# A change to a kernel

A Trainium2 kernel in raw Bass. Each change is traced through the code before it is run; then its result is given, and at the end why.

## The inputs

From the reference program:

~~~python
D_MODEL = 2048
BATCH = 1
SEQ = 512
DEPTH = 1
D_MIX = D_MODEL
D_ATTN = D_MIX // 2
D_CONV = D_MIX - D_ATTN
ATTN_HEAD_DIM = 64
ATTN_VALUE_DIM = 2 * ATTN_HEAD_DIM
N_ATTN_HEADS = D_ATTN // ATTN_VALUE_DIM
QK_COLS = N_ATTN_HEADS * 2 * ATTN_HEAD_DIM
V_COLS = N_ATTN_HEADS * ATTN_VALUE_DIM
GLU_COLS = 2 * D_CONV
D_IN_PROJ = 2 * QK_COLS + V_COLS + GLU_COLS
CONV_WIDTH = 31
QUERY_BLOCK = 128
REL_BUCKETS = 32
REL_MAX_EXACT = REL_BUCKETS // 2
REL_MAX_DISTANCE = 128
PEER_HEADS = 8
PEER_N_KEYS = 128
PEER_N_EXPERTS = PEER_N_KEYS * PEER_N_KEYS
PEER_KEY_DIM = 256
PEER_HALF_DIM = PEER_KEY_DIM // 2
PEER_TOPK = 16
PEER_TOKEN_BLOCK = 128
LN_EPS = 1e-5
DEEPNORM_ALPHA = (2.0 * DEPTH) ** 0.25
DEEPNORM_BETA = (8.0 * DEPTH) ** -0.25
kernel_name = "hybrid_diffattn_conformer_peer_deepnorm"
_drawn_inputs = setup_inputs
def setup_inputs(seed: int = 0) -> dict:
    key = jax.random.key(seed)
    ks = jax.random.split(key, 24)
    f32 = jnp.float32
    nrm = lambda k, shape: jax.random.normal(k, shape, f32)
    L = DEPTH
    return {
        "x": nrm(ks[0], (BATCH, SEQ, D_MODEL)),
        "w_in": nrm(ks[1], (L, D_MODEL, D_IN_PROJ)) * D_MODEL ** -0.5,
        "b_glu": 0.02 * nrm(ks[2], (L, GLU_COLS)),
        "conv_w": nrm(ks[3], (L, CONV_WIDTH, D_CONV)) * CONV_WIDTH ** -0.5,
        "conv_b": 0.02 * nrm(ks[4], (L, D_CONV)),
        "conv_ln_g": 1.0 + 0.02 * nrm(ks[5], (L, D_CONV)),
        "conv_ln_b": 0.02 * nrm(ks[6], (L, D_CONV)),
        "lambda_q1": 0.1 * nrm(ks[7], (L, ATTN_HEAD_DIM)),
        "lambda_k1": 0.1 * nrm(ks[8], (L, ATTN_HEAD_DIM)),
        "lambda_q2": 0.1 * nrm(ks[9], (L, ATTN_HEAD_DIM)),
        "lambda_k2": 0.1 * nrm(ks[10], (L, ATTN_HEAD_DIM)),
        "subln_g": 1.0 + 0.02 * nrm(ks[11], (L, ATTN_VALUE_DIM)),
        "rel_bias": 0.1 * nrm(ks[12], (REL_BUCKETS, N_ATTN_HEADS)),
        "w_out": nrm(ks[13], (L, D_MIX, D_MODEL)) * (D_MIX ** -0.5) * DEEPNORM_BETA,
        "ln1_g": 1.0 + 0.02 * nrm(ks[14], (L, D_MODEL)),
        "ln1_b": 0.02 * nrm(ks[15], (L, D_MODEL)),
        "peer_wq": nrm(ks[16], (L, D_MODEL, PEER_HEADS * PEER_KEY_DIM)) * D_MODEL ** -0.5,
        "peer_keys": nrm(ks[17], (L, PEER_HEADS, 2, PEER_N_KEYS, PEER_HALF_DIM)) * PEER_HALF_DIM ** -0.5,
        "peer_u": nrm(ks[18], (L, PEER_N_EXPERTS, D_MODEL)) * D_MODEL ** -0.5,
        "peer_v": nrm(ks[19], (L, PEER_N_EXPERTS, D_MODEL)) * DEEPNORM_BETA,
        "ln2_g": 1.0 + 0.02 * nrm(ks[20], (L, D_MODEL)),
        "ln2_b": 0.02 * nrm(ks[21], (L, D_MODEL)),
    }
def setup_inputs(seed=0):
    import zlib
    import numpy as np
    out = dict(_drawn_inputs(seed))
    spreads = {}
    factors = {'b_glu': 2.91,
     'conv_ln_g': 2.832,
     'conv_ln_b': 3.117,
     'lambda_q2': 3.453,
     'lambda_k2': 5.172,
     'ln2_g': 8.247,
     'ln2_b': 7.945,
     'lambda_q1': 3.561,
     'lambda_k1': 4.627,
     'subln_g': 2.932}
    for name, (base, spread) in spreads.items():
        noise = np.random.default_rng([zlib.crc32(name.encode()), seed]).standard_normal(out[name].shape)
        drawn = base * np.exp(spread * noise) if base else spread * noise
        out[name] = __import__('jax').numpy.asarray(drawn.astype(out[name].dtype))
    for name, factor in factors.items():
        out[name] = (out[name] * factor).astype(out[name].dtype)
    return out
~~~

## The kernel

This version passes the check below. Parts that the changes do not touch are left out, as marked.

~~~python
import math
from contextlib import ExitStack, contextmanager
import numpy as np
import concourse.bass as bass
from concourse import mybir
from concourse.alu_op_type import AluOpType as ALU
F32 = mybir.dt.float32
F32R = mybir.dt.float32r
BF16 = mybir.dt.bfloat16
U32 = mybir.dt.uint32
ACT = mybir.ActivationFunctionType
AX_X = mybir.AxisListType.X
P = 128
T = 512
TT = T // P
D = 2048
KT = D // P
CB = 512
HEADS = 8
DH = 64
DC = 1024
CT = DC // P
TAPS = 31
BUCKETS = 32
MAX_EXACT = BUCKETS // 2
MAX_DISTANCE = 128
PH = 8
NK = 128
TOPK = 16
HC = 2 * PH
EPS = 1e-5
ALPHA = 2.0 ** 0.25
LAMBDA_INIT = 0.8 - 0.6 * math.exp(-0.3 * 0)
MASKED = -1.0e30
TAKEN = -3.0e38
QK_COLS = HEADS * 2 * DH
V_COL0 = 2 * QK_COLS
GLU_COL0 = V_COL0 + HEADS * 2 * DH
PIECES = 4
LOADS = KT // PIECES
B_QK, B_V, B_OUT, B_WQ, BLOCKS = 4, 8, 10, 14, 18
GROUPS = NK // PIECES
ROUTE_CHUNKS = 6
GATE_CHUNKS = 4
QUADS = P // 4 // GATE_CHUNKS
STORE_CHUNKS = 4
AHEAD = TT * (ROUTE_CHUNKS + GATE_CHUNKS) + STORE_CHUNKS
AHEAD_GROUPS = AHEAD // PIECES
BV = 640
SPAN = T + P - 1
def bucket_ranges():
    out = [[] for _ in range(BUCKETS)]
    for n in range(T):
        b = n
        if n >= MAX_EXACT:
            b = MAX_EXACT + int(math.log(n / MAX_EXACT) / math.log(MAX_DISTANCE / MAX_EXACT) * (BUCKETS - MAX_EXACT))
            b = min(b, BUCKETS - 1)
        out[b].append(n)
    return [(o[0], o[-1]) if o else None for o in out]
class Steps:
    def __init__(self, eng, sem, start=0):
        self.eng, self.sem, self.total = eng, sem, start
    def __call__(self, ins):
        self.total = self.total + 1
        return ins.then_inc(self.sem, 1)
    def wait(self, behind=0):
        self.eng.wait_ge(self.sem, self.total - behind)
    @contextmanager
    def loop(self, start, end, per):
        before = self.total
        with self.eng.Fori(start, end) as i:
            self.total = before + (i - start) * per
            yield i
        self.total = before + (end - start) * per
def layer(nc, x, w_in, b_glu, conv_w, conv_b, conv_ln_g, conv_ln_b, lq1, lk1, lq2, lk2, subln_g,
          rel_bias, w_out, ln1_g, ln1_b, peer_wq, peer_keys, peer_u, peer_v, ln2_g, ln2_b, out):
    bias_rows = nc.dram_tensor("bias_rows", [HEADS, BV], F32, kind="Internal")
    gates = nc.dram_tensor("gates", [NK, NK, T], F32, kind="Internal")
    acts = nc.dram_tensor("acts", [NK, NK, T], F32, kind="Internal")
    scores_d = nc.dram_tensor("scores", [TT, P, HC * NK], F32, kind="Internal")
    resid = nc.dram_tensor("resid", [TT, P, D], F32, kind="Internal")
    top = [16512]
    def place(name, shape, dt, at=None):
        size = int(np.prod(shape[1:])) * {F32: 4, F32R: 4, BF16: 2, U32: 4}[dt]
        if at is None:
            at = top[0]
            top[0] += (size + 31) // 32 * 32
        return nc.alloc_sbuf_tensor_at(name, shape, dt, offset=at), at, at + size
    def fixed(name, shape, dt):
        return place(name, shape, dt)[0]
    actT = fixed("actT", [P, 2, KT, T], F32R)
    raw, RAW, _ = place("raw", [P, 2, PIECES, CB], F32)
    hl, HL, _ = place("hl", [P, PIECES, 2, CB], F32R)
# ... lines 94 to 112 left out
    X = top[0]
    END = 229344
    def region(name, shape, dt, at):
        h, _, end = place(name, shape, dt, at)
        assert end <= END, (name, end - END)
        return h, (end + 31) // 32 * 32
# ... lines 119 to 155 left out
    gbuf, e_ = region("gbuf", [P, NK, P], F32, X)
# ... lines 157 to 160 left out
    raw_v, e_ = region("raw_v", [P, 2, PIECES, CB], F32, X)
    gb2, _ = region("gb2", [P, 2, D], F32, X)
    hl_v, e_ = region("hl_v", [P, PIECES, 2, CB], F32R, e_)
# ... lines 164 to 168 left out
    with ctx:
        psum = ctx.enter_context(nc.psum_tensor("psum", [P, 8, CB], F32))
        def sem(name):
            return ctx.enter_context(nc.semaphore(name))
# ... lines 173 to 245 left out
        g_mm = sem("g_mm")
        g_ev = sem("g_ev")
        g_out = [sem(f"g_out{r}") for r in range(4)]
# ... lines 249 to 259 left out
        ut_lo = sem("ut_lo")
# ... lines 261 to 264 left out
        w_lo = sem("w_lo")
# ... lines 266 to 269 left out
        RT_STEPS = 136
        PARAMS = 11 * 16
        PRODUCTS = ((0, 0), (0, 1), (1, 0))
        def wait_bank(eng, b, c):
            if c < 3:
                eng.wait_ge(bank_done, b * 3 + (c + 1))
            else:
                eng.wait_ge(piece_used, b * KT + (KT + PIECES))
        block = ctx.enter_context(nc.Block())
        @block.sync
        def _(sp):
            for tt in range(TT):
                sp.dma_start(xrow[:, tt, :], x[0, tt * P:(tt + 1) * P, :]).then_inc(x_in[tt], 16)
            def load(n, slot, w, row, col, dst=raw):
                if not (isinstance(n, int) and n < 2):
                    sp.wait_ge(piece_lo, n * PIECES - PIECES)
                src = w[0, bass.ds(row, PIECES * P), bass.ds(col, CB)]
                sp.dma_start(dst[:, slot, :, :], src.rearrange("(j p) c -> p j c", p=P)).then_inc(raw_in[slot], 16)
            def load_block(b, w, col, r0=0):
                for r in range(r0, LOADS):
                    load(b * LOADS + r, r % 2, w, r * PIECES * P, col)
# ... lines 291 to 302 left out
            sp.wait_ge(bv_built, 1)
            sp.dma_start(bias_rows.ap(), bv[:, :]).then_inc(bias_out, 16)
            load_block(0, w_in, glu_col[0], 2)
            for b in range(1, B_QK):
                load_block(b, w_in, glu_col[b])
            sp.wait_ge(bias_out, 16)
            def load_bias(h, slot):
                sp.dma_start(bias_t[:, slot, :],
                             bass.AP(bias_rows, h * BV, [[1, P], [1, T]])).then_inc(bias_in[slot], 16)
# ... lines 312 to 326 left out
            sp.wait_ge(at_pv, HEADS * TT + 2)
            for n, v in enumerate((ln1_g, ln1_b)):
                sp.dma_start(gb1[:, n, :], bass.AP(v.tensor, v.offset, [[0, P], [1, D]])).then_inc(gb_in, 16)
            load_block(B_OUT, w_out, 0, 2)
# ... lines 331 to 336 left out
            for tt in range(TT):
                sp.wait_ge(acc_ok, tt + 1)
                sp.dma_start(resid.ap()[tt], acc[:, tt, :]).then_inc(res_st, 16)
            for tt in range(TT):
                sp.wait_ge(sc_ok, 4 * tt + 4)
                sp.dma_start(scores_d.ap()[tt], sc_all[:, tt, :]).then_inc(sc_st, 16)
            sp.wait_ge(sc_st, TT * 16)
            def load_scores(tt):
                sp.dma_start(sc[:, :, :].rearrange("p h n -> p (h n)"), scores_d.ap()[tt]).then_inc(sc_in, 16)
            def load_u(n, slot):
                if not (isinstance(n, int) and n < 2):
                    sp.wait_ge(ut_ps, n * 4 - 4)
                sp.dma_start(u_in[:, slot, :], peer_u[0, bass.ds(n * P, P), :]).then_inc(u_ld[slot], 16)
            def store_acts(n, slot):
                sp.wait_ge(gelu_ok, n + 3)
                sp.dma_start(acts.ap()[bass.ds(n, 1), :, :].rearrange("a j t -> j (a t)"), act_o[:, slot, :]
                             ).then_inc(act_st[slot], 16)
            def load_weights(m, c):
                sp.wait_ge(w_made, m + 1)
                sp.dma_start(gate_in[:, c, :], gates.ap()[bass.ds(m, 1), :, :].rearrange("a j t -> j (a t)")
                             ).then_inc(g_ld[c], 16)
                sp.wait_ge(w_lo, m + 1)
                sp.wait_ge(act_st[c % 2], (m - (c % 2)) * 8 + 32)
                sp.dma_start(act_in[:, c, :], acts.ap()[bass.ds(m, 1), :, :].rearrange("a j t -> j (a t)")
                             ).then_inc(act_ld[c], 16)
            def load_v(g, c):
                load((g + BLOCKS) * LOADS + c, c % 2, peer_v, g * (PIECES * P), c * CB, raw_v)
            for s in range(2):
                sp.sem_inc(act_st[s], 16)
            sp.wait_ge(piece_lo, BLOCKS * KT)
            load_u(0, 0)
            load_u(1, 1)
            load_scores(0)
            n0 = 0
            for tt in range(TT):
                with sp.Fori(0, ROUTE_CHUNKS // 2) as i:
                    for c in range(2):
                        load_u(i * 2 + (n0 + c + 2), c)
                        store_acts(i * 2 + (n0 + c), c)
                n0 += ROUTE_CHUNKS
                if tt + 1 < TT:
                    sp.wait_ge(rt, RT_STEPS * (tt + 1))
                    load_scores(tt + 1)
                with sp.Fori(0, GATE_CHUNKS // 2) as i:
                    for c in range(2):
                        load_u(i * 2 + (n0 + c + 2), c)
                        store_acts(i * 2 + (n0 + c), c)
                n0 += GATE_CHUNKS
                sp.wait_ge(g_ev, 32 * (tt + 1) + 2)
                for r in range(4):
                    i4 = slice(r * NK // 4, (r + 1) * NK // 4)
                    sp.dma_start(gates.ap().rearrange("i j t -> j i t")[:, i4, tt * P:(tt + 1) * P],
                                 gbuf[:, i4, :]).then_inc(g_out[r], 16)
            sp.wait_ge(g_mm, T + 8)
            for tt in range(TT):
                sp.dma_start(acc[:, tt, :], resid.ap()[tt]).then_inc(res_in, 16)
            with sp.Fori(0, STORE_CHUNKS // 2) as i:
                for c in range(2):
                    load_u(i * 2 + (n0 + c + 2), c)
                    store_acts(i * 2 + (n0 + c), c)
            n0 += STORE_CHUNKS
            assert n0 == AHEAD
            for r in range(4):
                sp.wait_ge(g_out[r], TT * 16)
            for c in range(4):
                load_weights(c, c)
            load_v(0, 0)
            load_v(0, 1)
            def group_loads(g, with_u, last_u, last):
                for c in range(4):
                    if c < 2:
                        load_v(g, c + 2)
                    elif not last:
                        load_v(g + 1, c - 2)
                    if not last:
                        load_weights(g * 4 + (4 + c), c)
                    n = g * 4 + (AHEAD + c)
                    if with_u:
                        if not (last_u and c >= 2):
                            load_u(n + 2, c % 2)
                        store_acts(n, c % 2)
            with sp.Fori(0, GROUPS - AHEAD_GROUPS - 1) as g:
                group_loads(g, True, False, False)
            group_loads(GROUPS - AHEAD_GROUPS - 1, True, True, False)
            with sp.Fori(GROUPS - AHEAD_GROUPS, GROUPS - 1) as g:
                group_loads(g, False, False, False)
            group_loads(GROUPS - 1, False, False, True)
            sp.wait_ge(piece_lo, (BLOCKS + GROUPS) * KT)
            for n, v in enumerate((ln2_g, ln2_b)):
                sp.dma_start(gb2[:, n, :], bass.AP(v.tensor, v.offset, [[0, P], [1, D]])).then_inc(ln2_in, 16)
            for tt in range(TT):
                sp.wait_ge(ln_y, TT + tt + 1)
                sp.dma_start(out[0, tt * P:(tt + 1) * P, :], acc[:, tt, :]).then_inc(y_out, 16)
            sp.wait_ge(y_out, TT * 16)
            for s in range(2):
                sp.wait_ge(act_st[s], NK // 2 * 16 + 16)
        @block.gpsimd
        def _(pool):
            nc.gpsimd.memset(ident[:, :], 0.0).then_inc(consts, 1)
            nc.gpsimd.memset(ones[:, :], 1.0).then_inc(consts, 1)
            nc.gpsimd.iota(iota_row[:, :], pattern=[[1, P]], base=0, channel_multiplier=0,
                           allow_small_or_imprecise_dtypes=True).then_inc(consts, 1)
            nc.gpsimd.iota(iota_top[:, :], pattern=[[1, TOPK]], base=0, channel_multiplier=0,
                           allow_small_or_imprecise_dtypes=True).then_inc(consts, 1)
            nc.gpsimd.memset(map_scale[:, :], DH ** -0.5).then_inc(consts, 1)
            pool.wait_ge(consts, 5)
            nc.gpsimd.affine_select(out=ident[:, :], in_=ident[:, :], compare_op=ALU.not_equal, fill=1.0,
                                    base=0, pattern=[[-1, P]], channel_multiplier=1).then_inc(consts, 1)
            nc.gpsimd.affine_select(out=map_scale[:, 0:1], in_=map_scale[:, 0:1], compare_op=ALU.is_gt, fill=0.0,
                                    base=DH, pattern=[[0, 1]], channel_multiplier=-1).then_inc(consts, 1)
            nc.gpsimd.affine_select(out=map_scale[:, 1:2], in_=map_scale[:, 1:2], compare_op=ALU.is_ge, fill=0.0,
                                    base=-DH, pattern=[[0, 1]], channel_multiplier=1).then_inc(consts, 1)
            pool.wait_ge(consts, 8)
            def lows(p, k0, k1, raw=raw, hl=hl):
                for k in range(k0, k1):
                    slot = k % PIECES
                    pool.wait_ge(piece_hi, p + (k + 1))
                    nc.gpsimd.tensor_tensor(hl[:, slot, 1, :], raw[:, k // PIECES % 2, slot, :],
                                            hl[:, slot, 0, :].bitcast(F32), ALU.subtract).then_inc(piece_lo, 1)
            lows(0, 0, PIECES)
            with pool.Fori(0, B_OUT) as b:
                lows(b * KT, PIECES, KT + PIECES)
            for ct in range(CT):
                pool.wait_ge(cl_hi, ct + 1)
                nc.gpsimd.tensor_tensor(actT[:, 1, CT + ct, :], conv_y[:, ct, :],
                                        actT[:, 0, CT + ct, :].bitcast(F32), ALU.subtract).then_inc(cl_lo, 1)
            pool.wait_ge(qk_ok, 4 * 4 + 8)
            with pool.Fori(0, HEADS) as h:
                pool.wait_ge(at_log, h * TT + 4)
                for m in range(2):
                    nc.gpsimd.tensor_tensor(qz[:, m, :], qk[:, bass.ds(h, 1), :].rearrange("p a t -> p (a t)"),
                                            bass.AP(map_scale, m, [[2, P], [0, T]]), ALU.mult).then_inc(qz_ok, 1)
            with pool.Fori(B_OUT, BLOCKS - 1) as b:
                lows(b * KT, PIECES, KT + PIECES)
            lows((BLOCKS - 1) * KT, PIECES, KT)
            def u_low(n, kq):
                pool.wait_ge(ut_raw, n * 4 + (kq + 3))
                nc.gpsimd.tensor_tensor(utT[:, kq, 1, :, :], ut_raw_s[:, kq % 2, :, :],
                                        utT[:, kq, 0, :, :].bitcast(F32), ALU.subtract).then_inc(ut_lo, 1)
            with pool.Fori(0, AHEAD) as n:
                for kq in range(4):
                    u_low(n, kq)
            def weight_lows(n, c):
                pool.wait_ge(w_hi, n + 1)
                nc.gpsimd.tensor_tensor(w_hl[:, c, 1, :], act_in[:, c, :], w_hl[:, c, 0, :].bitcast(F32),
                                        ALU.subtract).then_inc(w_lo, 1)
            pool.sem_inc(w_lo, 4)
            lows(BLOCKS * KT, 0, PIECES, raw_v, hl_v)
            for c in range(4):
                weight_lows(c, c)
            with pool.Fori(0, GROUPS - 1) as g:
                lows((g + BLOCKS) * KT, PIECES, KT + PIECES, raw_v, hl_v)
                for c in range(4):
                    weight_lows(g * 4 + (4 + c), c)
            lows((BLOCKS + GROUPS - 1) * KT, PIECES, KT, raw_v, hl_v)
        @block.scalar
        def _(act):
            def highs(p, load0, k0, k1, raw=raw, hl=hl):
                for k in range(k0, k1):
                    slot, rs = k % PIECES, k // PIECES % 2
                    if slot == 0:
                        act.wait_ge(raw_in[rs], load0 * 32 + 16 * (k // PIECES // 2 + 1))
                    act.wait_ge(piece_used, p + (k + 1))
                    nc.scalar.activation(hl[:, slot, 0, :], raw[:, rs, slot, :], ACT.Copy).then_inc(piece_hi, 1)
            def block_highs(b, k0=PIECES, k1=KT + PIECES, raw=raw, hl=hl):
                highs(b * KT, b, k0, k1, raw, hl)
            act.sem_inc(sig_ok, 4)
            act.sem_inc(at_o, 1)
            act.sem_inc(qk_ok, 8)
            act.sem_inc(qp_ok, 8)
            act.sem_inc(g_ev, 2)
            act.sem_inc(gelu_ok, 2)
            block_highs(0, 0, PIECES)
            act.wait_ge(chan_t, 1)
            nc.scalar.activation(chan[:, :, :], psum[:, 7, 0:CT * (TAPS + 5)].rearrange("p (c r) -> p c r", c=CT),
                                 ACT.Copy).then_inc(chan_ok, 1)
            def transposed_highs(base):
                for u in range(TT * 4):
                    tt, kq = u // 4, u % 4
                    act.wait_ge(tr_ps, base + u + 1)
                    nc.scalar.activation(actT[:, 0, 4 * kq:4 * kq + 4, tt * P:(tt + 1) * P],
                                         psum[:, u % 4, :].rearrange("p (k t) -> p k t", k=4),
                                         ACT.Copy).then_inc(tr_hi, 1)
# ... lines 520 to 523 left out
            with act.Fori(0, 2) as j:
                block_highs(j * 2)
                act.wait_ge(glu_ok, j * 4 + 4)
                for c in range(4):
                    wait_bank(act, j * 2, c)
                    nc.scalar.activation(sig[:, c, :], psum[:, c, :], ACT.Sigmoid,
                                         bias=chan[:, bass.ds(j * 4 + c, 1), TAPS + 4:TAPS + 5].rearrange("p a b -> p (a b)")
                                         ).then_inc(sig_ok, 1)
                block_highs(j * 2 + 1)
            with act.Fori(0, 2) as i:
                for half in range(2):
                    block_highs(i * 2 + (B_QK + half))
                    for c in range(4):
                        wait_bank(act, i * 2 + (B_QK + half), c)
# ... lines 538 to 544 left out
            for half in range(2):
                block_highs(B_V + half)
                if half == 0:
                    for c in range(4):
# ... lines 549 to 564 left out
            def exps(s, t):
                act.wait_ge(at_max, s + 1)
                for m in range(2):
                    e = ex[:, t % 2, m, 0:(t + 1) * P]
                    nc.scalar.activation(e, e, ACT.Exp, bias=neg_max[:, t % 2, m:m + 1],
                                         accum_out=esum[:, t % 2, m:m + 1]).then_inc(at_exp, 1)
            def keep_head(h):
                act.wait_ge(at_pv, h * TT + (TT + 2))
                act.wait_ge(at_o, h + 1)
                o = qk[:, bass.ds(h, 1), :].rearrange("p a t -> p (a t)")
                nc.scalar.activation(o, psum[:, 6, :], ACT.Copy)
                for t in range(TT):
                    last = nc.scalar.activation(junk[:, t, :], psum[:, 6, t * P:(t + 1) * P], ACT.Square,
                                                accum_out=ms[:, bass.ds(h * TT + t, 1)])
                last.then_inc(at_o, 1)
            def attention_heads(h, last):
                for k in range(2 * TT):
                    s, t = h * TT + k, k % TT
                    if not (last and k == 2 * TT - 1):
                        exps(s + 1, (t + 1) % TT)
                    act.wait_ge(at_tr, s + 2)
                    act.wait_ge(at_pv, s + 1)
                    nc.scalar.activation(pT[:, t % 2, 0:(t + 1) * P], psum[:, 4 + t % 2, 0:(t + 1) * P],
                                         ACT.Copy).then_inc(at_pt, 1)
                    if k == TT:
                        keep_head(h)
                keep_head(h + 1)
# ... lines 592 to 608 left out
            for r in range(4):
                act.wait_ge(keys_t, r + 1)
                nc.scalar.activation(keysT[:, 4 * r:4 * r + 4, :], psum[:, 4 + r, :].rearrange("p (k n) -> p k n", k=4),
                                     ACT.Copy).then_inc(keys_ok, 1)
            for b in range(B_WQ, BLOCKS):
                half = b % 2
                block_highs(b, PIECES, KT + PIECES if b + 1 < BLOCKS else KT)
                for c in range(4):
                    wait_bank(act, b, c)
                    nc.scalar.activation(qp[:, 4 * (b - B_WQ) + c, :], psum[:, 4 * half + c, :], ACT.Copy).then_inc(qp_ok, 1)
            act.wait_ge(res_st, TT * 16)
            for tt in range(TT):
                for r in range(4):
                    act.wait_ge(sc_ps, 4 * tt + r + 1)
                    nc.scalar.activation(sc_all[:, tt, 4 * r * NK:4 * (r + 1) * NK],
                                         psum[:, 4 * (tt % 2) + r, :], ACT.Copy).then_inc(sc_ok, 1)
            def u_high(n, kq, keep_raw):
                squares = psum[:, 4 + kq % 2, :].rearrange("p (k e) -> p k e", k=4)
                act.wait_ge(ut_ps, n * 4 + (kq + 1))
                act.wait_ge(ut_used, n * 4 + (kq + 1))
                nc.scalar.activation(utT[:, kq, 0, :, :], squares, ACT.Copy).then_inc(ut_hi, 1)
                if keep_raw:
                    act.wait_ge(ut_lo, n * 4 + (kq + 1))
                    nc.scalar.activation(ut_raw_s[:, kq % 2, :, :], squares, ACT.Copy).then_inc(ut_raw, 1)
            def gelu(n, c):
                act.wait_ge(ut_used, n * 4 + 8)
                act.wait_ge(act_st[c % 2], (n - (c % 2)) * 8 + 16)
                nc.scalar.activation(act_o[:, c % 2, :], psum[:, 6 + c % 2, :], ACT.Gelu).then_inc(gelu_ok, 1)
            def weight_highs(m, c):
                act.wait_ge(w_made, m + 5)
                if not (isinstance(m, int) and m < 4):
                    act.wait_ge(piece_used, m * 4 - 3 * c + (BLOCKS * KT - 16 + 12 + 1 + PIECES))
                nc.scalar.activation(w_hl[:, c, 0, :], act_in[:, c, :], ACT.Copy).then_inc(w_hi, 1)
            def keep_gates(quad, tt, b):
                act.wait_ge(g_mm, quad * 4 + (tt * P + 12))
                nc.scalar.activation(gbuf[:, :, bass.ds(quad * 4, 4)].rearrange("p i t -> p t i"),
                                     psum[:, b, :].rearrange("p (t i) -> p t i", t=4), ACT.Copy).then_inc(g_ev, 1)
            u_high(0, 0, True)
            u_high(0, 1, True)
            def plain_chunks(n0, count, last):
                def pair(i, end):
                    for c in range(2):
                        n = i * 2 + (n0 + c)
                        u_high(n, 2, True)
                        u_high(n, 3, True)
                        for kq in range(2):
                            u_high(n + 1, kq, not (end and c))
                        gelu(n, c)
                if last:
                    with act.Fori(0, count // 2 - 1) as i:
                        pair(i, False)
                    pair(count // 2 - 1, True)
                else:
                    with act.Fori(0, count // 2) as i:
                        pair(i, False)
            n0 = 0
            for tt in range(TT):
                plain_chunks(n0, ROUTE_CHUNKS - 2, False)
                act.wait_ge(rt, RT_STEPS * tt + 123)
                nc.scalar.activation(ij[:, 2, :], ij[:, 2, :], ACT.Exp).then_inc(g_exp, 1)
                plain_chunks(n0 + ROUTE_CHUNKS - 2, 2, False)
                n0 += ROUTE_CHUNKS
                if tt:
                    for r in range(4):
                        act.wait_ge(g_out[r], 16 * tt)
                with act.Fori(0, GATE_CHUNKS // 2) as i:
                    for c in range(2):
                        n = i * 2 + (n0 + c)
                        for part in range(4):
                            for b in range(2):
                                keep_gates(i * (2 * QUADS) + (c * QUADS + 2 * part + b), tt, b)
                            if part < 2:
                                u_high(n, 2 + part, True)
                            if part == 2:
                                gelu(n, c)
                        u_high(n + 1, 0, True)
                        u_high(n + 1, 1, True)
                n0 += GATE_CHUNKS
            plain_chunks(n0, STORE_CHUNKS, True)
            for r in range(4):
                act.wait_ge(g_out[r], TT * 16)
            block_highs(BLOCKS, 0, PIECES, raw_v, hl_v)
            for c in range(4):
                weight_highs(c, c)
            def expert_group(g, with_u, last_u):
                for c in range(4):
                    n = g * 4 + (AHEAD + c)
                    k0 = PIECES * c
                    if c:
                        block_highs(g + BLOCKS, k0, k0 + 1, raw_v, hl_v)
                    if with_u:
                        u_high(n, 2, False)
                    if c:
                        block_highs(g + BLOCKS, k0 + 1, k0 + 2, raw_v, hl_v)
                    if with_u:
                        u_high(n, 3, False)
                    if c:
                        block_highs(g + BLOCKS, k0 + 2, k0 + 4, raw_v, hl_v)
                    if with_u:
                        if not (last_u and c == 3):
                            u_high(n + 1, 0, False)
                            u_high(n + 1, 1, False)
                        gelu(n, c)
                block_highs(g + BLOCKS, KT, KT + PIECES, raw_v, hl_v)
                for c in range(4):
                    weight_highs(g * 4 + (4 + c), c)
            with act.Fori(0, GROUPS - AHEAD_GROUPS - 1) as g:
                expert_group(g, True, False)
            expert_group(GROUPS - AHEAD_GROUPS - 1, True, True)
            with act.Fori(GROUPS - AHEAD_GROUPS, GROUPS - 1) as g:
                expert_group(g, False, False)
            block_highs(BLOCKS + GROUPS - 1, PIECES, KT, raw_v, hl_v)
            act.wait_ge(ln_stat, 40)
            nc.scalar.activation(ln_rstd[:, :, :], ln_mv[:, :, 1:2], ACT.Sqrt, bias=EPS).then_inc(ln_std, 1)
        @block.tensor
        def _(pe):
            pe.sem_inc(piece_used, PIECES)
            pe.sem_inc(at_tr, 1)
            pe.sem_inc(at_pv, 2)
            pe.sem_inc(at_log, 4)
            pe.sem_inc(g_mm, 8)
            pe.sem_inc(ut_used, 4)
            pe.wait_ge(consts, 8)
            pe.wait_ge(par_in, PARAMS)
# ... lines 733 to 736 left out
            def transposes(base, src, ready):
                for u in range(TT * 4):
                    tt, kq = u // 4, u % 4
                    if kq == 0:
                        ready(tt)
                    if base + u >= 4:
                        pe.wait_ge(tr_lo, base + u - 3)
                    for kk in range(4):
                        last = nc.tensor.transpose(psum[:, u % 4, kk * P:(kk + 1) * P],
                                                   src[:, tt, (4 * kq + kk) * P:(4 * kq + kk + 1) * P], ident[:, :])
                    last.then_inc(tr_ps, 1)
            transposes(0, xrow, lambda tt: pe.wait_ge(x_in[tt], 16))
            def column_block(b, first_bank, weights_stationary):
                for k in range(KT):
                    slot = k % PIECES
                    pe.wait_ge(piece_lo, b * KT + (k + 1))
                    for c in range(4):
                        for n, (wi, ai) in enumerate(PRODUCTS):
                            w = hl[:, slot, wi, :]
                            a = actT[:, ai, k, :]
                            if weights_stationary:
                                lhsT, rhs = w[:, c * P:(c + 1) * P], a
                            else:
                                lhsT, rhs = a[:, c * P:(c + 1) * P], w
                            last = nc.tensor.matmul(psum[:, first_bank + c, :], lhsT, rhs,
                                                    start=(k == 0 and n == 0), stop=(k == KT - 1 and n == 2))
                        if k == KT - 1 and c < 3:
                            last.then_inc(bank_done, 1)
                    last.then_inc(piece_used, 1)
# ... lines 766 to 792 left out
            def logits(h, s, t):
                if t == 0:
                    pe.wait_ge(qz_ok, h * 2 + 2)
                pe.wait_ge(at_add, s)
                for m in range(2):
                    last = nc.tensor.matmul(psum[:, 2 * (t % 2) + m, 0:(t + 1) * P], qz[:, m, t * P:(t + 1) * P],
                                            qk[:, bass.ds(h + HEADS, 1), 0:(t + 1) * P].rearrange("p a t -> p (a t)"),
                                            start=True, stop=True)
                last.then_inc(at_log, 1)
            def values(h, s, t):
                pe.wait_ge(at_pt, s + 1)
                if t == 0:
                    pe.wait_ge(at_o, h + 1)
                for j in range(t + 1):
                    last = nc.tensor.matmul(psum[:, 6, t * P:(t + 1) * P], pT[:, t % 2, j * P:(j + 1) * P],
                                            vN[:, j, bass.ds(h * P, P)], start=j == 0, stop=j == t)
                last.then_inc(at_pv, 1)
# ... lines 810 to 864 left out
            def pick_transposes(tt):
                pe.wait_ge(rt, RT_STEPS * tt + 135)
                for n in range(3):
                    last = nc.tensor.transpose(psum[:, 2, n * P:(n + 1) * P], ij[:, n, :], ident[:, :])
                last.then_inc(pick_t, 1)
            def gate_tables(quad, tt, b):
                pe.wait_ge(hot_ok, quad + (tt * 32 + 1))
                pe.wait_ge(g_ev, quad + (tt * 32 + 1))
                for t in range(4):
                    nc.tensor.matmul(psum[:, b, t * P:(t + 1) * P], hot[:, b, 0, t, :], hot[:, b, 1, t, :],
                                     start=True, stop=True).then_inc(g_mm, 1)
            def u_transposes(n, c, kq, freed=ut_raw):
                if kq == 0:
                    pe.wait_ge(u_ld[c % 2], n_loads(n, c))
                pe.wait_ge(freed, n * 4 + (kq + 1))
                for kk in range(4):
                    last = nc.tensor.transpose(psum[:, 4 + kq % 2, kk * P:(kk + 1) * P],
                                               u_in[:, c % 2, (4 * kq + kk) * P:(4 * kq + kk + 1) * P], ident[:, :])
                last.then_inc(ut_ps, 1)
            def n_loads(n, c):
                return (n - (c % 2)) * 8 + 16
            def u_products(n, c, kq):
                pe.wait_ge(ut_lo, n * 4 + (kq + 3))
                if kq == 0:
                    pe.wait_ge(gelu_ok, n + 1)
                for kk in range(4):
                    for m, (ui, ai) in enumerate(PRODUCTS):
                        last = nc.tensor.matmul(psum[:, 6 + c % 2, :], utT[:, kq, ui, kk, :], actT[:, ai, 4 * kq + kk, :],
                                                start=(kq == 0 and kk == 0 and m == 0),
                                                stop=(kq == 3 and kk == 3 and m == 2))
                last.then_inc(ut_used, 1)
            def u_chunk(n, c, last=False, tables=None, freed=ut_raw, freed_next=ut_raw):
                u_products(n, c, 0)
                if tables:
                    tables(0)
                u_transposes(n, c, 2, freed)
                u_products(n, c, 1)
                if tables:
                    tables(1)
                u_transposes(n, c, 3, freed)
                u_products(n, c, 2)
                if tables:
                    tables(2)
                u_products(n, c, 3)
                if tables:
                    tables(3)
                if not last:
                    u_transposes(n + 1, (c + 1) % 4, 0, freed_next)
                    u_transposes(n + 1, (c + 1) % 4, 1, freed_next)
            def v_stage(g, c):
                for j in range(PIECES):
                    pe.wait_ge(piece_lo, (g + BLOCKS) * KT + (c * PIECES + j + 1))
                    if c == 0:
                        pe.wait_ge(w_lo, g * 4 + (j + 5))
                    for tt in range(TT):
                        if j == 0:
                            pe.wait_ge(v_added, (g * 4 + c) * 4 + (tt + 1))
                        for m, (wi, vi) in enumerate(PRODUCTS):
                            last = nc.tensor.matmul(psum[:, tt, :], w_hl[:, j, wi, tt * P:(tt + 1) * P], hl_v[:, j, vi, :],
                                                    start=(j == 0 and m == 0), stop=(j == PIECES - 1 and m == 2))
                        if j == PIECES - 1 and tt < TT - 1:
                            last.then_inc(v_ready, 1)
                    last.then_inc(piece_used, 1)
            u_transposes(0, 0, 0)
            u_transposes(0, 0, 1)
            n0 = 0
            for tt in range(TT):
                with pe.Fori(0, ROUTE_CHUNKS // 2) as i:
                    for c in range(2):
                        u_chunk(i * 2 + (n0 + c), c)
                n0 += ROUTE_CHUNKS
                pick_transposes(tt)
                with pe.Fori(0, GATE_CHUNKS // 2) as i:
                    for c in range(2):
                        def tables(part):
                            for b in range(2):
                                gate_tables(i * (2 * QUADS) + (c * QUADS + 2 * part + b), tt, b)
                        u_chunk(i * 2 + (n0 + c), c, tables=tables)
                n0 += GATE_CHUNKS
            with pe.Fori(0, STORE_CHUNKS // 2) as i:
                for c in range(2):
                    u_chunk(i * 2 + (n0 + c), c)
            with pe.Fori(0, GROUPS - AHEAD_GROUPS - 1) as g:
                for c in range(4):
                    u_chunk(g * 4 + (AHEAD + c), c, freed=ut_lo, freed_next=ut_lo)
                    v_stage(g, c)
            g = GROUPS - AHEAD_GROUPS - 1
            for c in range(4):
                u_chunk(g * 4 + AHEAD + c, c, last=c == 3, freed=ut_lo, freed_next=ut_lo)
                v_stage(g, c)
            with pe.Fori(GROUPS - AHEAD_GROUPS, GROUPS) as g:
# ... lines 956 to 958 left out
        def _(dve):
            dve.sem_inc(glu_ok, 4)
            dve.sem_inc(conv_step, 1)
            dve.sem_inc(out_ok, 8)
            dve.sem_inc(ut_lo, 2)
            dve.sem_inc(ut_raw, 2)
            dve.sem_inc(w_made, 4)
            dve.sem_inc(v_added, 4)
            dve.wait_ge(par_in, PARAMS)
            nc.vector.memset(bv[:, 0:P - 1], MASKED)
            nc.vector.tensor_copy(bv[:, P - 1:P - 1 + MAX_EXACT], rel_t[:, 0:MAX_EXACT])
            for b, span in enumerate(bucket_ranges()):
                if b >= MAX_EXACT and span:
                    n = span[1] - span[0] + 1
# ... lines 973 to 977 left out
            nc.vector.reduce_sum(lam_s[:, :], lam_pr[:, :, :], AX_X).then_inc(lam_step, 1)
            nc.vector.tensor_scalar(sub_g[:, :], sub_g[:, :], 1.0 - LAMBDA_INIT, None, ALU.mult)
            def transposed_lows(base):
                for u in range(TT * 4):
                    tt, kq = u // 4, u % 4
                    at = (slice(None), slice(4 * kq, 4 * kq + 4), slice(tt * P, (tt + 1) * P))
                    dve.wait_ge(tr_hi, base + u + 1)
                    nc.vector.tensor_tensor(actT[:, 1, at[1], at[2]], psum[:, u % 4, :].rearrange("p (k t) -> p k t", k=4),
                                            actT[:, 0, at[1], at[2]].bitcast(F32), ALU.subtract).then_inc(tr_lo, 1)
# ... lines 987 to 990 left out
            dve.wait_ge(lam_step, 3)
            nc.vector.tensor_scalar(neg_lam[:, :], neg_lam[:, :], -LAMBDA_INIT, None, ALU.add).then_inc(lam_step, 1)
            dve.wait_ge(lam_step, 4)
            dve.wait_ge(chan_ok, 1)
# ... lines 995 to 1026 left out
            def add_bias(i, s, t, slot):
                n = (t + 1) * P
                if t == 0:
                    dve.wait_ge(bias_in[slot], i * 16 + 16)
                dve.wait_ge(at_log, s + 5)
                if not (isinstance(s, int) and s == 0):
                    dve.wait_ge(at_tr, s)
                row = bass.AP(bias_t, slot * T + n - 1, [[2 * T, P], [0, 2], [-1, n]])
                nc.vector.tensor_tensor(ex[:, t % 2, :, 0:n], psum[:, 2 * (t % 2):2 * (t % 2) + 2, 0:n], row,
                                        ALU.add).then_inc(at_add, 1)
            def maxima(s, t):
                dve.wait_ge(at_add, s + 1)
                nc.vector.tensor_reduce(neg_max[:, t % 2, :], ex[:, t % 2, :, 0:(t + 1) * P], AX_X, ALU.max,
                                        negate=True).then_inc(at_max, 1)
# ... lines 1041 to 1068 left out
            def head_scale(h):
                o = qk[:, h, :].rearrange("p (t d) -> p t d", t=TT)
                r = bass.AP(ms, h * TT, [[HEADS * TT, P], [1, TT], [0, P]])
                nc.vector.tensor_tensor(o, o, r, ALU.mult).then_inc(fin_n, 1)
# ... lines 1073 to 1126 left out
            def route_tile(tt):
                dve.wait_ge(sc_in, tt * 16 + 16)
                top16(sc, sc2, top_v, top_i, HC)
                route.wait()
                first = bass.AP(top_v, 0, [[HC * TOPK, P], [2 * TOPK, PH], [1, TOPK], [0, TOPK]])
                second = bass.AP(top_v, TOPK, [[HC * TOPK, P], [2 * TOPK, PH], [0, TOPK], [1, TOPK]])
                route(nc.vector.tensor_tensor(cand[:, :, :].rearrange("p h (a b) -> p h a b", a=TOPK), first, second, ALU.add))
                route.wait()
                top16(cand, spare3, best_v, best_c, PH)
# ... lines 1136 to 1138 left out
                route(nc.vector.tensor_tensor(ij[:, 2, :].rearrange("p (h k) -> p h k", h=PH), best_v[:, :, :], head_max,
                                              ALU.subtract))
                route(nc.vector.tensor_scalar(pick_u[:, 0, :, :], best_c[:, :, :], 4, None, ALU.logical_shift_right))
                route(nc.vector.tensor_scalar(pick_u[:, 1, :, :], best_c[:, :, :], 15, None, ALU.bitwise_and))
                route.wait()
                route(nc.vector.tensor_copy(pick_f[:, :, :, :], pick_u[:, :, :, :]))
# ... lines 1145 to 1163 left out
            def hot_rows(quad, tt, b):
                dve.wait_ge(g_mm, quad * 4 + (tt * P + 4))
                i_row = bass.AP(iota_row, 0, [[P, P], [0, 4], [1, P]])
                j_of = bass.AP(picks, quad * 4 + P, [[3 * P, P], [1, 4], [0, P]])
                nc.vector.tensor_tensor(hot[:, b, 0, :, :], i_row, j_of, ALU.is_equal)
                for t in range(4):
                    at = bass.ds(quad * 4 + t, 1)
                    last = nc.vector.tensor_scalar(hot[:, b, 1, t, :], iota_row[:, :], picks[:, 0, at], picks[:, 2, at],
                                                   ALU.is_equal, ALU.mult)
                last.then_inc(hot_ok, 1)
            for tt in range(TT):
                route_tile(tt)
                assert route.total == RT_STEPS * (tt + 1)
                route.wait()
                with dve.Fori(0, P // 8) as i:
                    for b in range(2):
                        hot_rows(i * 2 + b, tt, b)
            def u_low(n, kq):
                dve.wait_ge(ut_hi, n * 4 + (kq + 1))
                nc.vector.tensor_tensor(utT[:, kq, 1, :, :], psum[:, 4 + kq % 2, :].rearrange("p (k e) -> p k e", k=4),
                                        utT[:, kq, 0, :, :].bitcast(F32), ALU.subtract).then_inc(ut_lo, 1)
            def gate(m, c):
                dve.wait_ge(act_ld[c], m * 4 + (16 - 4 * c))
                dve.wait_ge(g_ld[c], m * 4 + (16 - 4 * c))
                nc.vector.tensor_tensor(act_in[:, c, :], act_in[:, c, :], gate_in[:, c, :], ALU.mult).then_inc(w_made, 1)
            def accumulate(g, c):
                for tt in range(TT):
                    v = g * 4 + c
                    if tt < TT - 1:
                        dve.wait_ge(v_ready, v * 3 + (tt + 1))
                    else:
                        dve.wait_ge(piece_used, v * PIECES + (BLOCKS * KT + 2 * PIECES))
                    a = acc[:, tt, c * CB:(c + 1) * CB]
                    nc.vector.tensor_tensor(a, a, psum[:, tt, :], ALU.add).then_inc(v_added, 1)
            u_low(AHEAD, 0)
            u_low(AHEAD, 1)
            for c in range(4):
                gate(c, c)
            dve.wait_ge(res_in, TT * 16)
            def expert_group(g, with_u, last_u):
                for c in range(4):
                    n = g * 4 + (AHEAD + c)
                    if with_u:
                        u_low(n, 2)
                        u_low(n, 3)
                        if not (last_u and c == 3):
                            u_low(n + 1, 0)
                            u_low(n + 1, 1)
                    gate(g * 4 + (4 + c), c)
                    accumulate(g, c)
            with dve.Fori(0, GROUPS - AHEAD_GROUPS - 1) as g:
                expert_group(g, True, False)
            expert_group(GROUPS - AHEAD_GROUPS - 1, True, True)
# ... lines 1217 to 1224 left out
_INS = ["x", "w_in", "b_glu", "conv_w", "conv_b", "conv_ln_g", "conv_ln_b", "lambda_q1", "lambda_k1", "lambda_q2",
        "lambda_k2", "subln_g", "rel_bias", "w_out", "ln1_g", "ln1_b", "peer_wq", "peer_keys", "peer_u", "peer_v",
        "ln2_g", "ln2_b"]
def kernel(**inputs):
# ... lines 1229 to 1232 left out
    for name in _INS:
        a = np.ascontiguousarray(inputs[name])
        arrays[f"in_{name}"] = a
        args.append(nc.dram_tensor(f"in_{name}", a.shape, mybir.dt.from_np(a.dtype), kind="ExternalInput").ap())
    out = nc.dram_tensor("out", (1, T, D), F32, kind="ExternalOutput").ap()
    layer(nc, *args, out)
    result = run_bass_kernel_spmd(nc, [arrays], core_ids=[0])
    return result.results[0]["out"]
~~~

## The check

Each version is built for the chip and then run in the instruction-level simulator with its race detector on. The run must end, and the outputs must be finite and agree with the reference within bounds. A version can fail by a data race, a semaphore race, a deadlock, NaN or inf, wrong values, a read of memory that it has not written, or a refusal by the build. The simulator fills memory that was never written with NaN and refuses most reads of bytes that still belong to an earlier tile.

## Change 1, to the kernel above

~~~diff
--- before.py
+++ after.py
@@ -43,7 +43,7 @@
 ROUTE_CHUNKS = 6
 GATE_CHUNKS = 4
 QUADS = P // 4 // GATE_CHUNKS
-STORE_CHUNKS = 4
+STORE_CHUNKS = 8
 AHEAD = TT * (ROUTE_CHUNKS + GATE_CHUNKS) + STORE_CHUNKS
 AHEAD_GROUPS = AHEAD // PIECES
 BV = 640
@@ -367,41 +367,45 @@
             load_u(0, 0)
             load_u(1, 1)
             load_scores(0)
-            n0 = 0
-            for tt in range(TT):
-                with sp.Fori(0, ROUTE_CHUNKS // 2) as i:
+            def chunk_io(n0, count, stored=None):
+                first = 0
+                if stored is not None:
+                    first = 4
+                    sp.wait_ge(g_ev, 32 * (stored + 1) + 2)
+                    for n, r in enumerate((0, 3, 1, 2)):
+                        load_u(n0 + n + 2, n % 2)
+                        i4 = slice(r * NK // 4, (r + 1) * NK // 4)
+                        sp.dma_start(gates.ap().rearrange("i j t -> j i t")[:, i4, stored * P:(stored + 1) * P],
+                                     gbuf[:, i4, :]).then_inc(g_out[r], 16)
+                        store_acts(n0 + n, n % 2)
+                if first == count:
+                    return
+                with sp.Fori(first // 2, count // 2) as i:
                     for c in range(2):
                         load_u(i * 2 + (n0 + c + 2), c)
                         store_acts(i * 2 + (n0 + c), c)
+            n0 = 0
+            for tt in range(TT):
+                chunk_io(n0, ROUTE_CHUNKS, tt - 1 if tt else None)
                 n0 += ROUTE_CHUNKS
                 if tt + 1 < TT:
                     sp.wait_ge(rt, RT_STEPS * (tt + 1))
                     load_scores(tt + 1)
-                with sp.Fori(0, GATE_CHUNKS // 2) as i:
-                    for c in range(2):
-                        load_u(i * 2 + (n0 + c + 2), c)
-                        store_acts(i * 2 + (n0 + c), c)
+                chunk_io(n0, GATE_CHUNKS)
                 n0 += GATE_CHUNKS
-                sp.wait_ge(g_ev, 32 * (tt + 1) + 2)
-                for r in range(4):
-                    i4 = slice(r * NK // 4, (r + 1) * NK // 4)
-                    sp.dma_start(gates.ap().rearrange("i j t -> j i t")[:, i4, tt * P:(tt + 1) * P],
-                                 gbuf[:, i4, :]).then_inc(g_out[r], 16)
-            sp.wait_ge(g_mm, T + 8)
+            chunk_io(n0, 4, TT - 1)
+            sp.wait_ge(g_out[0], TT * 16)
+            load_v(0, 0)
+            load_v(0, 1)
+            sp.wait_ge(g_out[3], TT * 16)
+            for c in range(4):
+                load_weights(c, c)
             for tt in range(TT):
                 sp.dma_start(acc[:, tt, :], resid.ap()[tt]).then_inc(res_in, 16)
-            with sp.Fori(0, STORE_CHUNKS // 2) as i:
-                for c in range(2):
-                    load_u(i * 2 + (n0 + c + 2), c)
-                    store_acts(i * 2 + (n0 + c), c)
-            n0 += STORE_CHUNKS
-            assert n0 == AHEAD
-            for r in range(4):
+            chunk_io(n0 + 4, STORE_CHUNKS - 4)
+            assert n0 + STORE_CHUNKS == AHEAD
+            for r in range(1, 3):
                 sp.wait_ge(g_out[r], TT * 16)
-            for c in range(4):
-                load_weights(c, c)
-            load_v(0, 0)
-            load_v(0, 1)
             def group_loads(g, with_u, last_u, last):
                 for c in range(4):
                     if c < 2:
@@ -432,6 +436,7 @@
                 sp.wait_ge(act_st[s], NK // 2 * 16 + 16)
         @block.gpsimd
         def _(pool):
+            pool.sem_inc(w_lo, 4)
             nc.gpsimd.memset(ident[:, :], 0.0).then_inc(consts, 1)
             nc.gpsimd.memset(ones[:, :], 1.0).then_inc(consts, 1)
             nc.gpsimd.iota(iota_row[:, :], pattern=[[1, P]], base=0, channel_multiplier=0,
@@ -480,13 +485,13 @@
                 pool.wait_ge(w_hi, n + 1)
                 nc.gpsimd.tensor_tensor(w_hl[:, c, 1, :], act_in[:, c, :], w_hl[:, c, 0, :].bitcast(F32),
                                         ALU.subtract).then_inc(w_lo, 1)
-            pool.sem_inc(w_lo, 4)
             lows(BLOCKS * KT, 0, PIECES, raw_v, hl_v)
             for c in range(4):
                 weight_lows(c, c)
             with pool.Fori(0, GROUPS - 1) as g:
-                lows((g + BLOCKS) * KT, PIECES, KT + PIECES, raw_v, hl_v)
+                lows((g + BLOCKS) * KT, PIECES, KT, raw_v, hl_v)
                 for c in range(4):
+                    lows((g + BLOCKS) * KT, KT + c, KT + c + 1, raw_v, hl_v)
                     weight_lows(g * 4 + (4 + c), c)
             lows((BLOCKS + GROUPS - 1) * KT, PIECES, KT, raw_v, hl_v)
         @block.scalar
@@ -677,17 +682,13 @@
                         for part in range(4):
                             for b in range(2):
                                 keep_gates(i * (2 * QUADS) + (c * QUADS + 2 * part + b), tt, b)
-                            if part < 2:
-                                u_high(n, 2 + part, True)
-                            if part == 2:
-                                gelu(n, c)
-                        u_high(n + 1, 0, True)
-                        u_high(n + 1, 1, True)
+                            u_high(n + part // 2, (2 + part) % 4, True)
+                        gelu(n, c)
                 n0 += GATE_CHUNKS
             plain_chunks(n0, STORE_CHUNKS, True)
-            for r in range(4):
-                act.wait_ge(g_out[r], TT * 16)
+            act.wait_ge(g_out[1], TT * 16)
             block_highs(BLOCKS, 0, PIECES, raw_v, hl_v)
+            act.wait_ge(g_out[2], TT * 16)
             for c in range(4):
                 weight_highs(c, c)
             def expert_group(g, with_u, last_u):
@@ -709,8 +710,8 @@
                             u_high(n + 1, 0, False)
                             u_high(n + 1, 1, False)
                         gelu(n, c)
-                block_highs(g + BLOCKS, KT, KT + PIECES, raw_v, hl_v)
                 for c in range(4):
+                    block_highs(g + BLOCKS, KT + c, KT + c + 1, raw_v, hl_v)
                     weight_highs(g * 4 + (4 + c), c)
             with act.Fori(0, GROUPS - AHEAD_GROUPS - 1) as g:
                 expert_group(g, True, False)
@@ -905,11 +906,12 @@
                 u_products(n, c, 2)
                 if tables:
                     tables(2)
+                if not last:
+                    u_transposes(n + 1, (c + 1) % 4, 0, freed_next)
                 u_products(n, c, 3)
                 if tables:
                     tables(3)
                 if not last:
-                    u_transposes(n + 1, (c + 1) % 4, 0, freed_next)
                     u_transposes(n + 1, (c + 1) % 4, 1, freed_next)
             def v_stage(g, c):
                 for j in range(PIECES):
@@ -1195,6 +1197,7 @@
                         dve.wait_ge(piece_used, v * PIECES + (BLOCKS * KT + 2 * PIECES))
                     a = acc[:, tt, c * CB:(c + 1) * CB]
                     nc.vector.tensor_tensor(a, a, psum[:, tt, :], ALU.add).then_inc(v_added, 1)
+            dve.wait_ge(ut_lo, AHEAD * 4 + 2)
             u_low(AHEAD, 0)
             u_low(AHEAD, 1)
             for c in range(4):
~~~

### Trace

1. Hunks in order.
   - `STORE_CHUNKS` 4→8, so AHEAD 44→48 and AHEAD_GROUPS 11→12.
   - Sync: `chunk_io` spreads the gate stores (gbuf, `g_out[r]`) among `load_u`/`store_acts`. The `g_mm` wait is dropped. `load_v` and `load_weights` move earlier, behind `g_out[0]` and `g_out[3]`.
   - Pool: `sem_inc(w_lo, 4)` goes to the top, and piece lows KT..KT+3 interleave with `weight_lows`.
   - Scalar: gate chunks reorder `u_high`/`gelu`, the `g_out` waits are split, and KT highs interleave with `weight_highs`.
   - Tensor: `u_transposes(n+1, 0)` goes before `u_products(n, 3)` (banks 4, 6/7).
   - Vector: a wait for `ut_lo` of AHEAD*4+2 is added.

2. Chunk numbers. Tile 0 has `chunk_io(0,6)` and `chunk_io(6,4)`: loads 2..11, stores 0..9. Tile 1, `chunk_io(10,6,0)`: the Python part loads 12..15 and stores 10..13; `Fori(2,3)` gives loads 16, 17 and stores 14, 15. The tail `chunk_io(40,4,3)` loads 42..45, stores 40..43 and returns at `first == count`. `chunk_io(44,4)` loads 46..49 and stores 44..47. Every chunk appears once with slot n%2, and 40+8=48 meets the assert. Last group: g=32-12-1=19, n=76+48+3=127. The counts agree.

3. Can the `g_ev` wait stall sync before `load_u(12)`? It needs 34: all 32 `keep_gates` of tile 0, in chunks 6..9. Those chunks reach transposes (10,0) and (10,1). Loads 10 and 11 were issued in sync iterations 8 and 9. Scores for tile 1 are requested before the gate chunks. The wait can be met.

4. gbuf reuse. Scalar waits `g_out[r]` ≥ 16*tt before tile tt's gate copies. The fourth store is issued after `store_acts` 10..12 in tile 1, whose gelus belong to `plain_chunks(10, 4)`, ahead of that wait. No cycle. One DMA per `g_out[r]` is in flight: the next store needs `g_ev`, whose gate copies follow the previous full count.

5. Scalar's gate-chunk order is (n,2), (n,3), (n+1,0), (n+1,1), then gelu(n), each after two `keep_gates`. Tensor order is P0, tables0, T2, P1, tables1, T3, P2, tables2, T(n+1,0), P3, tables3, T(n+1,1).
   - n=6: T(7,0) waits `ut_raw` ≥ 29, which is 2+27, the raw copy of (6,2), from part 0.
   - `u_high(7,0)` waits `ut_used` ≥ 29 = 4+25, P(6,0); its raw copy waits `ut_lo` ≥ 29, the low of (6,2).
   - tables3 need g_ev from part 2's copies, which need only tables2.
   - gelu(6) waits `ut_used` ≥ 32 = P(6,3).
   - P(8,0) waits `gelu_ok` ≥ 9, i.e. gelu(6).
   All are earlier in both streams. T(n+1,0) writes bank 4 while the open product group lies in bank 6 or 7, so no flags are cleared there.

6. Is u_in ready for the earlier transpose? T(n+1,0) waits `u_ld`. `load_u(n+1)` waits `ut_ps` ≥ 4n, chunk n-1's transposes, and is issued before `store_acts(n-1)`. Slot reuse by `load_u(n+2)` needs `ut_ps` ≥ 4n+4, all of chunk n. The count stays in program order.

7. Hand-over of `ut_lo` from Pool to Vector. T(48,0) now precedes P(47,3), so `u_high(48,0)` may finish while Pool still makes lows of chunk 47. Could Vector add to `ut_lo` too early, letting P(47,3)'s wait for 194 pass? `dve.wait_ge(ut_lo, AHEAD * 4 + 2)` is 194 = 2+192, exactly Pool's total. Pool's lows need only `ut_raw`, whose last `keep_raw` is `u_high(47,3)`. So Vector's increments follow all of Pool's, without a cycle. T(48,2) waits 195, Vector's first low, and that frees bank 4.

8. Removed `g_mm` wait. Old order protected acc by `g_mm` ≥ 520. Now `g_ev` ≥ 130 is waited in `chunk_io(40,4,3)`; the last `keep_gates` waits `g_mm` ≥ 31*4+384+12 = 520. The same event is covered transitively.

9. Early overwrites of gbuf (65536 bytes from X; quarter r is 16384 bytes). raw_v is 2*4*512*4 = 16384 bytes: quarter 0, behind `g_out[0]` ≥ 64. hl_v follows it, 16384 bytes: quarter 1, and Scalar waits `g_out[1]`. w_hl, act_in and gate_in sit in lines 164 to 168, left out; their addresses are not visible. From their indexing they need 16384+8192+8192 bytes, which fills quarters 2 and 3 if contiguous, and the waits `g_out[2]` before `weight_highs` and `g_out[3]` before `load_weights` fit w_hl first. Nothing printed contradicts that.

10. DRAM gates. `load_weights(0..3)` read rows i=0..3, inside the r=0 rows 0..31, all four tiles landed by `g_out[0]` ≥ 64. Rows 32 and up are read only in `group_loads`, after `g_out[1]` and `g_out[2]`; `g_out[3]` was waited already. Acts rows 0..3 need `act_st` 32 or 48, long since stored. Since each gelu waits its slot's previous store, later increments cannot fill in for these.

11. Early `load_weights(c)` waits `w_lo` ≥ c+1 and `w_made` ≥ c+1. Both start at 4, and `w_lo`'s comes at Pool's first instruction, so sync does not wait on Pool's loop of 48 chunks. `load_v(0,0)` and `load_v(0,1)` wait `piece_lo` 284 and 288, already met by 18*16. Sync goes on to `load_u(46)`. Nothing in between needs chunks 44 or later.

12. Interleaved KT pieces, g=0. Scalar does high 16, weight_high(4), high 17, weight_high(5). High 16 waits `piece_used` 288+17 and weight_high(4) waits 16+289=305, equal: v_stage(0,3) j=0 finished. For c=1 both are 306. Pool follows the same order. `load_v(1,2)` waits `piece_lo` 308, low 19, which now follows weight_lows(4..6); their gates come from loads issued in group 0. g=18 has the same relative values, and the last group's `lows(..., PIECES, KT)` has no tail.

13. T(n+1,0) in expert groups waits `ut_lo`. For n=50, T(51,0) needs `load_u(51)`, issued after `load_v(0,3)` (`piece_lo` 296, freed by v_stage(0,0)) and `load_weights(5)` (`w_lo` 6, before the groups). T(52,0) in chunk 51 needs `load_v(1,0)`'s 300: highs 8..11, freed by v_stage(0,1), with `u_high(50,3)` in chunk 50. T(53,0) in chunk 52 needs 304, freed by v_stage(0,2). None depends on the products following the moved transpose. `ut_lo` 4n+5 marks Vector's read of bank 4 for (n,2) finished.

14. Weighing: no fault appears in order, values or deadlock. The riskiest access is the early refill of gbuf's bytes by raw_v, hl_v, w_hl and act_in. It is closed by the `g_out[0]`, `g_out[1]`, `g_out[2]` and `g_out[3]` waits, with the placement of w_hl, act_in and gate_in the one unseen point. The next riskiest, the `ut_lo` hand-over, is closed by the added wait. The forecast is that the version should pass; were it to fail, a data race in that region would be the likeliest form.

Verdict before the run: it passes the check (chance of passing: 88 in 100).

### Result

The version passed the check.

## Why change 1 passed

A near version deadlocked:

~~~text
DeadlockException: Deadlock detected!
simulate(): machine quiescent with 6 timeline(s) still parked — deadlock:
  Core 0: ACT waits for PE, PE waits for SP, SP waits for PL, PL waits for ACT.
  The program has branches, so an instruction said to be still to come may never run.
  Core 0: ACT is stuck at I-4797 (EventSemaphore, just before kernel.py:634): ut_ps (Sem200) is 184 and must be >= 185. PE I-10646 (Matmult, kernel.py:882) adds 1 on each pass of its loop, and PE is stuck in that loop at I-15372; 37 more instructions would add to it.
[cut]
~~~

From that version to this one:

~~~diff
--- before.py
+++ after.py
@@ -437,4 +437,5 @@
         @block.gpsimd
         def _(pool):
+            pool.sem_inc(w_lo, 4)
             nc.gpsimd.memset(ident[:, :], 0.0).then_inc(consts, 1)
             nc.gpsimd.memset(ones[:, :], 1.0).then_inc(consts, 1)
@@ -485,5 +486,4 @@
                 nc.gpsimd.tensor_tensor(w_hl[:, c, 1, :], act_in[:, c, :], w_hl[:, c, 0, :].bitcast(F32),
                                         ALU.subtract).then_inc(w_lo, 1)
-            pool.sem_inc(w_lo, 4)
             lows(BLOCKS * KT, 0, PIECES, raw_v, hl_v)
             for c in range(4):
~~~

The easiest place to break is the early refill. Sync now calls `load_weights(c, c)` before `chunk_io(n0 + 4, STORE_CHUNKS - 4)`, so its `sp.wait_ge(w_lo, m + 1)` comes before `load_u(46)`. What keeps this right is `pool.sem_inc(w_lo, 4)` as Pool's first instruction: waits for 1 to 4 are met at once.

In the near version that increment stood after Pool's `with pool.Fori(0, AHEAD) as n:` loop. Its message has ACT waiting for `ut_ps` to reach 185, with 184 there. 185 is 46*4+1, `u_high(46, 0)`; 184 is 46 chunks of four transpose groups, 0 to 45. PE lacks u_in for chunk 46, since the loads before the refill end at 45. Sync is likely parked at `w_lo` ≥ 1 in `load_weights(0, 0)`. Pool waits in `u_low` for `ut_raw`, whose next increment ACT makes inside `u_high(46, 0)`, behind that `ut_ps` wait. That closes the printed cycle ACT, PE, SP, PL; the two hunks differ in nothing else.

The increment stands for four free slots of act_in, which the first trip does not have to wait for. The deciding rule comes from the code's program order and semaphore counts, confirmed by the message.

The trace in hindsight. The forecast was right. Step 11 decided it: it put the `w_lo` increment at "Pool's first instruction", so sync does not wait on Pool's loop of 48 chunks, exactly what the near version's deadlock shows. Recounted and agreeing: `ut_lo` 194 in step 7, `g_mm` 520 in step 8, 305 and 308 in step 12, 296, 300 and 304 in step 13. Step 9 rested on left-out placements of w_hl, act_in and gate_in; the pass under the race detector settles that doubt for the simulator only. The ordering of the gbuf refill on a chip was not run.

To carry over. When a load loop's prologue is moved ahead of loads that still feed another engine, find where each semaphore it waits on gets its initial credit. Check that this credit is not behind a loop that needs those later loads.
